# A change to a kernel

A Trainium2 kernel in raw Bass. Each change is traced through the code before it is run; then its result is given, and at the end why.

## The inputs

From the reference program:

~~~python
D_MODEL = 1024
BATCH = 1
SEQ = 1024
DEPTH = 2
DEC_BATCH = 1
DEC_SEQ = 64
PAST_LEN = 1024
CHUNK = 64
D_MIX = D_MODEL
A_WIDTH = D_MIX // 2
A_BLOCKS = 8
A_BLOCK_W = A_WIDTH // A_BLOCKS
CONV_W = 4
LRU_C = 8.0
B_HEAD_DIM = 64
B_WIDTH = D_MIX // 4
B_HEADS = B_WIDTH // B_HEAD_DIM
IDX_HEADS = 8
IDX_DIM = 32
TOPK_MAX = 256
C_HALF = 32
C_HEAD_DIM = 2 * C_HALF
C_WIDTH = D_MIX // 4
C_HEADS = C_WIDTH // C_HEAD_DIM
Q_BLOCK = 128
EPS = 1e-6
IN_SIZES = (A_WIDTH, A_WIDTH, B_WIDTH, B_WIDTH, B_WIDTH, B_WIDTH, IDX_HEADS * IDX_DIM, IDX_DIM, IDX_HEADS,
            C_WIDTH, C_WIDTH, C_WIDTH, C_WIDTH)
D_IN = sum(IN_SIZES)
kernel_name = 'hybrid_rglru_dsa_diffattn_stream_step'
~~~

The reference program's inputs, by name, type and shape:

~~~text
x_prompt: float32 [1, 1024, 1024]
x_sample: float32 [1, 64, 1024]
cache_a_conv: float32 [2, 1, 3, 512]
state_a_h: float32 [2, 1, 512]
cache_b_k: float32 [2, 1, 1024, 4, 64]
cache_b_v: float32 [2, 1, 1024, 4, 64]
cache_b_kidx: float32 [2, 1, 1024, 32]
cache_c_k: float32 [2, 1, 1024, 4, 64]
cache_c_v: float32 [2, 1, 1024, 4, 64]
norm_pre: float32 [2, 1024]
norm_post: float32 [2, 1024]
w_in: float32 [2, 1024, 3368]
w_out: float32 [2, 1024, 1024]
a_conv_w: float32 [2, 4, 512]
a_conv_b: float32 [2, 512]
a_rg_w: float32 [2, 8, 64, 64]
a_rg_b: float32 [2, 512]
a_in_w: float32 [2, 8, 64, 64]
a_in_b: float32 [2, 512]
a_lambda: float32 [2, 512]
c_lam_q1: float32 [2, 32]
c_lam_k1: float32 [2, 32]
c_lam_q2: float32 [2, 32]
c_lam_k2: float32 [2, 32]
c_subln: float32 [2, 64]
~~~

## The kernel

This version passes the check below. Parts that the changes do not touch are left out, as marked.

~~~python
import concourse.bass as bass
from concourse import mybir
from contextlib import ExitStack
DEPTH = 2
P = 128
DM = 1024
KT = DM // P
NPR, NSA = 1024, 64
N = NPR + NSA
NT = 9
SAMPLE = NT - 1
PAST = 1024
AW = 512
AJ = AW // P
TAPS = 4
AXW = (TAPS - 1) + NPR + (TAPS - 1) + NSA
ACW = AXW - (TAPS - 1)
AS0 = NPR + TAPS - 1
HB, DB = 4, 64
HC, DC = 4, 64
CHALF = 32
HI, DI = 8, 32
TOPK = 256
EPS = 1e-6
LRU_C = 8.0
BW = 256
UW = 256
BANK = 512
LOWEST = -3.4028234663852886e38
MASKED = -1e30
UNITS = ["iq", "ik", "ax0", "ax1", "cq", "bq", "ag0", "ag1", "ck", "bk", "bv", "bg", "cv", "cg"]
RING = 2
C_CONVW, C_CONVB, C_RB, C_IB, C_LAM, C_BUF, C_H0 = 0, 16, 20, 24, 28, 32, 44
C_GPRE, C_INIT, C_LAMV, C_SUB = 48, 56, 58, 58 + 4 * CHALF
C_N = C_SUB + DC
def rows(t):
    return P if t < SAMPLE else NSA
def width(t):
    return P * (t + 1) if t < SAMPLE else PAST + NSA
def pieces(w):
    return [(c, min(BANK, w - c)) for c in range(0, w, BANK)]
def even_pieces(w):
    n = -(-w // BANK)
    return [(w // n * i, BANK * i, w // n) for i in range(n)]
TOKENS = [(0, 384), (384, 384), (768, 320)]
FBANKS = 4
GATE = [(0, 364), (364, 364), (728, 363)]
TMG = [(0, 2), (2, 4), (4, 6), (6, 8), (8, 9)]
GATES_AT = [3, 5, 7, 9]
ROOT_AT = 14
SCORED = [t for t in range(NT) if width(t) > TOPK]
# ... lines 52 to 55 left out
SCW = _at
IXW = SCW // 2 + N
ORDER = [2, SAMPLE, 3, 0, 1, 4, 5, 6, 7]
BITS = 31
SPLITS = [6, 2, BITS - 8]
FIRST_PROJ = 3
BACKLOG = 4
YTR = 2
def units_of(t, kind):
    return 2 if (t, kind) == (SAMPLE, "B") else 4
ATT = [(t, kind, h) for t in ORDER for kind in "CB" for h in range(units_of(t, kind))]
NTH = [ORDER.index(t) for t, _, _ in ATT]
FIRST = [NTH.index(n) for n in range(NT)] + [len(ATT)]
FIRST_B = [FIRST[n] + 4 for n in range(NT)]
def maps_of(i):
    t, kind, _ = ATT[i]
    return 2 if kind == "C" and t != SAMPLE else 1
def last_map(n, kind):
    i = (FIRST_B[n] if kind == "C" else FIRST[n + 1]) - 1
    return ("qk", i, maps_of(i) - 1)
def schedule():
    units = ATT
    steps = []
    waiting = []
    finish = []
    def qk(i):
        return [("qk", i, m) for m in range(maps_of(i))]
    def some_proj():
        if not waiting:
            return []
        n, q = waiting.pop(0)
        return [("proj", n, q)] + ([("square", n)] if q == 3 else [])
    steps += qk(0)
    for i, (t, kind, h) in enumerate(units):
        nk = -(-width(t) // P)
        groups = [("tr", i, g) for g in range(-(-nk // 4))]
        nxt = qk(i + 1) if i + 1 < len(units) else []
        fill = []
        if i >= FIRST[ORDER.index(SAMPLE) + 1] + FIRST_PROJ and (kind == "C" or len(waiting) > BACKLOG):
            fill = some_proj()
        steps += nxt[:1]
        pv = [("pv", i - 1)] if i else []
        if len(groups) == 1:
            steps += pv
        if finish:
            steps.append(("rows", finish.pop(0)))
# ... lines 102 to 104 left out
        if len(groups) > 1:
            steps += pv
        steps += groups[1:]
        n = NTH[i]
        if i - FIRST[n] == YTR and n:
            steps.append(("ytr", n - 1))
            waiting += [(n - 1, q) for q in range(4)]
    steps.append(("pv", len(units) - 1))
    steps += [("rows", n) for n in finish]
    while waiting:
# ... lines 115 to 123 left out
    def mm(u, s, p):
        return [("mm", u, s, p, k) for k in range(KT)]
# ... lines 126 to 130 left out
    def after_piece(done):
        new = []
        if done in GATES_AT:
            j = GATES_AT.index(done)
            new += [("ga", j, g, p) for g in range(2) for p in range(3)]
        if done == ROOT_AT:
            new.append(("root",))
        return new
# ... lines 139 to 166 left out
KPIECES = [(u, s, p) for u in ("ck", "bk") for s in range(2) for p in range(len(TOKENS))]
STAGE = 384
STEPS = schedule()
FRONT = front()
STACKED = [n for n in range(NT) if ORDER[n] != SAMPLE]
PAD_C_AT = [FIRST_B[n] if ORDER[n] != SAMPLE else FIRST[n] + 1 for n in range(NT - 1)] + [None]
MAPS = [s for s in STEPS if s[0] == "qk"]
SLOT = {k: n for n, k in enumerate(MAPS)}
RINGJOB = {k: n for n, k in enumerate([("fm",) + s[1:4] if s[0] == "mm" else s for s in FRONT
                                       if s[0] in ("ga", "tm") or (s[0] == "mm" and s[4] == 0)])}
XJOB = {k: n for n, k in enumerate([s for s in FRONT if s[0] in ("xt", "iw", "iqs", "ix", "ixr")])}
UNIT_END = {u: ("fm", u, 1, 2) for u in UNITS[:10]} | {u: ("tm", u, len(TMG) - 1) for u in UNITS[10:]}
UNIT_END["ik"] = ("fm", "ik", 0, 2)
TJOB = {k: n for n, k in enumerate([s for s in STEPS if s[0] in ("tr", "ytr")])}
def groups_of(i):
    return -(-(-(-width(ATT[i][0]) // P)) // 4)
def build(nc, x0, w_in, acst, gate_w, npost, w_out, ckT, kidxT, vcache,
          y, o_k, o_ik, o_v, o_conv, o_h):
    f32, bf16, i32, u16 = mybir.dt.float32, mybir.dt.bfloat16, mybir.dt.int32, mybir.dt.uint16
    ALU = mybir.AluOpType
    ACT = mybir.ActivationFunctionType
    X = mybir.AxisListType.X
    ctx = ExitStack()
    with ctx:
        f32r = mybir.dt.float32r
        room = [nc.sbuf_base]
        def region(name, cols):
            at = (room[0] + 31) // 32 * 32
            room[0] = at + 4 * cols
            return nc.alloc_sbuf_tensor_at(name, [P, cols], f32, offset=at), at
        def rounded(name, cols, at):
            return nc.alloc_sbuf_tensor_at(name, [P, cols], f32r, offset=at)
        def sb(name, cols, dt=f32):
            at = (room[0] + 31) // 32 * 32
            room[0] = at + cols * (2 if dt == bf16 else 4)
            return nc.alloc_sbuf_tensor_at(name, [P, cols], dt, offset=at)
        r_xn, at_xn = region("r_xn", KT * N)
        r_qk, at_qk = region("r_qk", 8 * N)
        r_vg, at_vg = region("r_vg", NT * DM)
        r_ax, at_ax = region("r_ax", AJ * AXW)
        r_ag, at_ag = region("r_ag", AJ * N)
        r_ix, at_ix = region("r_ix", IXW)
        r_sc, at_sc = region("r_sc", SCW + 64)
        r_w, at_w = region("r_w", RING * KT * UW + 320)
        r_res, at_res = region("r_res", DM)
        r_q0, at_q0 = region("r_q0", DM)
        r_q1, at_q1 = region("r_q1", DM)
        cst = sb("cst", C_N)
        ident = sb("ident", P)
        diagm = sb("diagm", P, bf16)
        diag2 = sb("diag2", P, bf16)
        chunk = sb("chunk", P, bf16)
        mhalf = sb("mhalf", HC)
        selh = rounded("selh", P, (room[0] + 31) // 32 * 32)
        sell = rounded("sell", P, (room[0] + 31) // 32 * 32 + 4 * P)
        room[0] = (room[0] + 31) // 32 * 32 + 8 * P
        sm = sb("sm", 256)
        smi = sb("smi", 32, i32)
        xnT = r_xn[:, :].rearrange("p (k n) -> p k n", k=KT)
        kTc = r_xn[:, 0:4 * PAST].rearrange("p (c n) -> p c n", c=4)
        vc = r_xn[:, 4 * PAST:8 * PAST].rearrange("p (k n) -> p k n", k=8)
        wo = r_xn[:, 0:KT * DM].rearrange("p (k n) -> p k n", k=KT)
        qk = r_qk[:, :].rearrange("p (c n) -> p c n", c=8)
        QK0 = {"cq": 4, "bq": 6}
        vg = r_vg[:, :].rearrange("p (t n) -> p t n", t=NT)
        VG0 = {"bv": 0, "bg": 1, "cv": 2, "cg": 3}
        xt = [r_vg[:, t * DM:(t + 1) * DM] for t in range(NT)]
        xsq = r_qk[:, 4 * N:4 * N + DM]
        rl = [r_vg[:, b * N:(b + 1) * N] for b in range(2)]
        ac = [r_vg[:, j * ACW:(j + 1) * ACW] for j in range(AJ)]
        tw = [r_vg[:, (AJ + j) * ACW:(AJ + j + 1) * ACW] for j in range(AJ)]
        tall = r_vg[:, AJ * ACW:2 * AJ * ACW]
        ax = [r_ax[:, j * AXW:(j + 1) * AXW] for j in range(AJ)]
        yTb = [[vg[:, t, 256 + 512 * (c // 2) + P * (c % 2):256 + 512 * (c // 2) + P * (c % 2) + P]
                for t in range(NT)] for c in range(4)]
        yT4 = r_vg[:, :].rearrange("p (t a b c n) -> p t a b c n", t=NT, a=2, b=2, c=2)
        ag = r_ag[:, :].rearrange("p (j n) -> p j n", j=AJ)
        iks = rounded("iks", N, at_ix)
        ikcs = rounded("ikcs", PAST, at_ix + 4 * N)
        ikf = r_ix[:, N + PAST:2 * N + PAST]
        ikc = r_sc[:, SCW - PAST:SCW]
        iwT = r_sc[0:HI, SCW - PAST - N:SCW - PAST]
        iqs = [rounded("iqs%d" % b, HI * P, at_vg + 4 * (2 * N + b * HI * P)) for b in range(2)]
        iqp = [rounded("iq_" + b, 2 * N, at_qk + 4 * n * 2 * N) for n, b in enumerate(("hi", "lo"))]
        iq3 = [a[:, :].rearrange("p (c n) -> p c n", c=2) for a in iqp]
        iqs4 = [a[:, :].rearrange("p (g c n) -> p g c n", g=4, c=2) for a in iqs]
        kst = {"C": rounded("kst_c", 4 * N, at_qk)[:, :].rearrange("p (h n) -> p h n", h=4),
               "B": rounded("kst_b", 4 * N, at_ax)[:, :].rearrange("p (h n) -> p h n", h=4)}
        qc = [rounded("qc_" + b, 8 * P, at)[:, :].rearrange("p (g m c n) -> p g m c n", g=2, m=2, c=2)
              for b, at in (("hi", at_q0), ("lo", at_q1))]
        qb = [rounded("qb_" + b, 4 * P, at)[:, :].rearrange("p (g c n) -> p g c n", g=2, c=2)
              for b, at in (("hi", at_xn + 4 * KT * DM), ("lo", at_w + 4 * 3904))]
        kraw_st = [r_q1[:, b * STAGE:(b + 1) * STAGE] for b in range(2)]
        klo_st = [rounded("klo%d" % b, STAGE, at_q0 + 4 * b * STAGE) for b in range(2)]
        gpost = r_ix[:, SCW // 2:SCW // 2 + DM]
        xres = r_sc[:, 4 * N:4 * N + DM]
        qsc = r_res[:, 0:8 * NSA].rearrange("p (h c m n) -> p h c m n", h=2, c=2, m=2)
        qsb = r_res[:, 8 * NSA:12 * NSA].rearrange("p (c h n) -> p c h n", c=2, h=2)
        ksn = r_res[:, 12 * NSA:16 * NSA].rearrange("p (c n) -> p c n", c=4)
        ixh = r_ix[:, :].bitcast(bf16)
        unsel = {t: ixh[:, SC0[t]:SC0[t] + width(t)] for t in SCORED}
        eqs = ixh[:, SCW:SCW + N]
        eqn = r_ix[:, :].bitcast(u16)[:, SCW + N:SCW + 2 * N]
        sc = {t: r_sc[:, SC0[t]:SC0[t] + width(t)] for t in SCORED}
        ex = [r_sc[:, b * N:(b + 1) * N] for b in range(4)]
        ring = [r_w[:, b * KT * UW:(b + 1) * KT * UW].rearrange("p (k n) -> p k n", k=KT) for b in range(RING)]
        pT = [r_w[:, b * NT * P:(b + 1) * NT * P].rearrange("p (k n) -> p k n", k=NT) for b in range(2)]
        yt = [r_w[:, 2 * NT * P + b * 512:2 * NT * P + (b + 1) * 512] for b in range(2)]
        ysq = r_w[:, 2 * NT * P + 1024:2 * NT * P + 1024 + DC]
        mixsq = r_w[:, :].bitcast(bf16)[:, 2 * (2 * NT * P + 1024 + DC):2 * (2 * NT * P + 1024 + DC) + DM]
        mixsq2 = mixsq.rearrange("p (s b) -> p s b", s=2)
        wg = r_res[:, :].rearrange("p (j g n) -> p j g n", j=AJ, g=2)
        res = r_res
        res2, gpost2 = (a[:, :].rearrange("p (s b) -> p s b", s=2) for a in (r_res, gpost))
        ssx, rsx = sm[:, 0:NT], sm[:, 16:16 + NT]
        iw = sm[:, 32:32 + NT * HI].rearrange("p (t h) -> p t h", t=NT)
        cnt, need = sm[:, 104:111], sm[:, 112:119]
        sp4, nsp8 = sm[:, 124:128], sm[:, 220:224]
        spt = sm[:, 128:144].rearrange("p (a j) -> p a j", a=4)
        lams = sm[:, 144:148]
        nlam = sm[:, 148:149]
        negm = sm[:, 152:156]
        den = sm[:, 156:160]
        rden = sm[:, 160:164]
        mixc = sm[:, 164:166]
        msc, rsc = sm[:, 168:172], sm[:, 172:176]
        sso, rso = sm[:, 176:178], sm[:, 178:180]
        hl = sm[:, 184:192].rearrange("p (j g) -> p j g", j=AJ)
        cvl = sm[:, 192:216].rearrange("p (j g c) -> p j g c", j=AJ, g=2)
        lamp = sm[:, 216:217]
        v, smask, cb, kb = smi[:, 0:7], smi[:, 7:14], smi[:, 14:21], smi[:, 21:28]
        bits = sb("bits", 32, i32)
        lamjunk = r_q1[:, 0:CHALF]
        sub2 = sb("sub2", DC)
        ps = ctx.enter_context(nc.psum_tensor("ps", [P, 8 * BANK], f32))
        slot_ap = [ps[:, 0:3 * BANK], ps[:, 3 * BANK:6 * BANK]]
        tbank = ps[:, 6 * BANK:7 * BANK]
        obank = ps[:, 7 * BANK:7 * BANK + 2 * DC]
        mixb = ps[:, 2 * BANK:4 * BANK].rearrange("p (s b) -> p s b", s=2)
        SEMS = []
        def sem(name):
            s = ctx.enter_context(nc.semaphore(name))
            SEMS.append(s)
            return s
        ring_filled = [sem("ring_filled%d" % b) for b in range(FBANKS)]
        ring_drained = [sem("ring_drained%d" % b) for b in range(FBANKS)]
        x_filled = [sem("x_filled0"), sem("x_filled1")]
        x_drained = [sem("x_drained0"), sem("x_drained1")]
        filled = [sem("filled_a"), sem("filled_b")]
        drained = [sem("drained_a"), sem("drained_b")]
        t_filled, t_drained = sem("t_filled"), sem("t_drained")
        o_filled, o_drained = sem("o_filled"), sem("o_drained")
        mix_filled, mix_drained = sem("mix_filled"), sem("mix_drained")
        x_in = [sem("x_in%d" % t) for t in range(NT)]
        cst_in, wg_zero, wg_in = sem("cst_in"), sem("wg_zero"), sem("wg_in")
        w_ready = [sem("w_ready0"), sem("w_ready1")]
        ikc_in = sem("ikc_in")
        ss_ready, rs_ready, xs_ready = sem("ss_ready"), sem("rs_ready"), sem("xs_ready")
        rl_used = sem("rl_used")
        pads = sem("pads")
        conv_done, cvl_done = sem("conv_done"), sem("cvl_done")
        sp_e, sp_ready = sem("sp_e"), sem("sp_ready")
        dve_step, pool_step = sem("dve_step"), sem("pool_step")
        tanh_ready, ez_ready, ez1_ready = sem("tanh_ready"), sem("ez_ready"), sem("ez1_ready")
        ikf_ready, high_ready, kc_high, kc_low = sem("ikf_ready"), sem("high_ready"), sem("kc_high"), sem("kc_low")
        kn_low = sem("kn_low")
        qc_hi, qc_lo, qb_hi, qb_lo = sem("qc_hi"), sem("qc_lo"), sem("qb_hi"), sem("qb_lo")
        qc_in, qb_in = sem("qc_in"), sem("qb_in")
        qs_ready, qp_zero = sem("qs_ready"), sem("qp_zero")
        kraw_ready, klo_ready, ksn_ready = sem("kraw_ready"), sem("klo_ready"), sem("ksn_ready")
        k_stored = [sem("k_stored0"), sem("k_stored1")]
        klo_in = [sem("klo_in0"), sem("klo_in1")]
        decay_done, gx_done = sem("decay_done"), sem("gx_done")
        m2_ready, root_ready = sem("m2_ready"), sem("root_ready")
        u_ready, h_ready, ya_ready = sem("u_ready"), sem("h_ready"), sem("ya_ready")
        hl_ready = sem("hl_ready")
        sel_ready = sem("sel_ready")
        lam_s, lam_e, lam_ready = sem("lam_s"), sem("lam_e"), sem("lam_ready")
        negm_ready, comb_ready = sem("negm_ready"), sem("comb_ready")
        yh_ready, y_ready = sem("yh_ready"), sem("y_ready")
        yT_ready = sem("yT_ready")
        sso_ready, rso_ready, res_ready = sem("sso_ready"), sem("rso_ready"), sem("res_ready")
        xres_in = sem("xres_in")
        kc_in, wo_in, gpost_in = sem("kc_in"), sem("wo_in"), sem("gpost_in")
        stored, y_stored, ik_stored = sem("stored"), sem("y_stored"), sem("ik_stored")
        setup = ctx.enter_context(nc.semaphore("setup"))
        bits_made = ctx.enter_context(nc.semaphore("bits_made"))
        diag_made = ctx.enter_context(nc.semaphore("diag_made"))
        with nc.Block() as block:
            @block.vector
            def _(dve):
                for b in range(BITS):
                    ins = nc.vector.memset(sm[:, 224 + b:225 + b], float(2 ** (BITS - 1 - b)))
                ins.then_inc(bits_made, 1)
                dve.wait_ge(bits_made, 1)
                nc.vector.tensor_copy(bits[:, 0:BITS], sm[:, 224:224 + BITS]).then_inc(bits_made, 1)
                dve.wait_ge(setup, 4)
                idr = r_xn[:, 0:P]
                nc.vector.tensor_copy(idr, ident[:, :]).then_inc(setup, 1)
                dve.wait_ge(setup, 5)
                fold = r_xn[:, P:P + DI]
                nc.vector.tensor_tensor(fold, idr[:, 0:DI], idr[:, DI:2 * DI], ALU.add).then_inc(setup, 1)
                dve.wait_ge(setup, 6)
                nc.vector.tensor_tensor(fold, fold, idr[:, 2 * DI:3 * DI], ALU.add).then_inc(setup, 1)
                dve.wait_ge(setup, 7)
                nc.vector.tensor_tensor(fold, fold, idr[:, 3 * DI:4 * DI], ALU.add).then_inc(setup, 1)
                dve.wait_ge(setup, 8)
                for n, m in enumerate((selh, sell)):
                    nc.vector.memset(m[:, :].bitcast(f32), 0.0).then_inc(setup, 1)
                    dve.wait_ge(setup, 9 + 3 * n)
                    for g in (n, n + 2):
                        nc.vector.tensor_copy(m[:, DI * g:DI * (g + 1)], fold).then_inc(setup, 1)
            @block.gpsimd
            def _(pool):
                nc.gpsimd.memset(ident[:, :], 0.0).then_inc(setup, 1)
                nc.gpsimd.memset(diagm[:, :], 0.0).then_inc(setup, 1)
                nc.gpsimd.memset(mhalf[:, :], -0.5)
                nc.gpsimd.memset(chunk[:, :], 0.0).then_inc(setup, 1)
                pool.wait_ge(setup, 3)
                nc.gpsimd.memset(chunk[0:64, 64:128], 1.0)
                nc.gpsimd.affine_select(out=ident[:, :], in_=ident[:, :], compare_op=ALU.not_equal, fill=1.0,
                                        base=0, pattern=[[-1, P]], channel_multiplier=1).then_inc(setup, 1)
                nc.gpsimd.affine_select(out=diagm[:, :], in_=diagm[:, :], compare_op=ALU.not_equal, fill=MASKED,
                                        base=0, pattern=[[-1, P]], channel_multiplier=1).then_inc(diag_made, 1)
                nc.gpsimd.memset(diag2[:, :], 0.0).then_inc(diag_made, 1)
                pool.wait_ge(diag_made, 2)
                for h in range(2):
                    nc.gpsimd.tensor_copy(diag2[0:NSA, NSA * h:NSA * (h + 1)], diagm[0:NSA, 0:NSA])
        def on_slot(key, w=3 * BANK, r=P):
            slot = slot_ap[SLOT[key] % 2][0:r, :]
            if ATT[key[1]][0] != SAMPLE and SLOT[key] % 2:
                slot = slot[:, BANK:]
            return slot[:, 0:min(w, slot.shape[1])]
        def wait_filled(eng, key):
            n = SLOT[key]
            eng.wait_ge(filled[n % 2], n // 2 + 1)
        def wait_drained(eng, key):
            n = SLOT[key]
            eng.wait_ge(drained[n % 2], n // 2 + 1)
        def drains(ins, key):
            return ins.then_inc(drained[SLOT[key] % 2], 1)
        def on_ring(key, w=BANK, r=P):
            b = RINGJOB[key] % FBANKS
            return ps[0:r, BANK * b:BANK * b + w]
        def wait_ring_filled(eng, key):
            n = RINGJOB[key]
            eng.wait_ge(ring_filled[n % FBANKS], n // FBANKS + 1)
        def wait_ring_drained(eng, key):
            n = RINGJOB[key]
            eng.wait_ge(ring_drained[n % FBANKS], n // FBANKS + 1)
        def drains_ring(ins, key):
            return ins.then_inc(ring_drained[RINGJOB[key] % FBANKS], 1)
        def wait_unit(eng, u, s):
            for p in range(len(TOKENS)):
                wait_ring_drained(eng, ("fm", u, s, p))
        def on_x(key, w=2 * BANK, r=P):
            b = FBANKS + 2 * (XJOB[key] % 2)
            return ps[0:r, BANK * b:BANK * b + w]
        def wait_x_filled(eng, key):
            n = XJOB[key]
            eng.wait_ge(x_filled[n % 2], n // 2 + 1)
        def wait_x_drained(eng, key):
            n = XJOB[key]
            eng.wait_ge(x_drained[n % 2], n // 2 + 1)
        def drains_x(ins, key):
            return ins.then_inc(x_drained[XJOB[key] % 2], 1)
        def tokens_ready(eng):
            for key in list(RINGJOB)[-FBANKS:]:
                wait_ring_drained(eng, key)
        def sample_v(kt, kind, h):
            n = 2 * DB if kind == "B" else DB
            col = (0 if kind == "B" else BW) + n * h
            if kt < PAST // P:
                return vc[:, kt, col:col + n], P
            col = {"B": 0, "C": 2}[kind] * BW + n * h
            return vg[0:NSA, SAMPLE, col:col + n], NSA
        def evac_pT(eng, copy, i, g):
            r, w = P, width(ATT[i][0])
            eng.wait_ge(t_filled, TJOB[("tr", i, g)] + 1)
            if i >= 2 and g == 0:
                eng.wait_ge(o_filled, i - 1)
# ... lines 448 to 455 left out
        def combine(dve, link, i, f):
            t, kind, h = ATT[i]
            r, w = P, width(t)
            vec = nc.vector
# ... lines 460 to 477 left out
        def divide(dve, i, link):
            t, kind, h = ATT[i]
            n, r = NTH[i], rows(t)
            vec = nc.vector
# ... lines 482 to 504 left out
        for layer in range(DEPTH):
            x_from = y if layer else x0
            with nc.Block() as block:
                @block.sync
                def _(sp):
                    def load_x(t):
                        r0 = P * t
                        sp.dma_start(xt[t][0:rows(t), :], x_from[r0:r0 + rows(t), :]).then_inc(x_in[t], 16)
                    def load_unit(u):
                        if u >= RING:
                            wait_ring_filled(sp, UNIT_END[UNITS[u - RING]])
                        sp.dma_start(ring[u % RING], w_in[layer, u]).then_inc(w_ready[u % RING], 16)
# ... lines 517 to 548 left out
                    def cross_c(n):
                        r = rows(ORDER[n])
                        for half, ready in zip(qc, (qc_hi, qc_lo)):
                            sp.wait_ge(ready, 4 * STACKED.index(n) + 4)
                            for g in range(2):
                                for m in range(2):
                                    p0, p1 = DB * g + CHALF * m, DB * (1 - g) + CHALF * m
                                    sp.dma_start(half[p1:p1 + CHALF, g, m, :, 0:r].bitcast(f32),
                                                 half[p0:p0 + CHALF, g, m, :, 0:r].bitcast(f32))\
                                      .then_inc(qc_in, 16)
                    def cross_b(n):
                        r = rows(ORDER[n])
                        for half, ready in zip(qb, (qb_hi, qb_lo)):
                            sp.wait_ge(ready, 2 * STACKED.index(n) + 2)
                            for g in range(2):
                                sp.dma_start(half[DB * (1 - g):DB * (2 - g), g, :, 0:r].bitcast(f32),
                                             half[DB * g:DB * (g + 1), g, :, 0:r].bitcast(f32)).then_inc(qb_in, 16)
# ... lines 566 to 581 left out
                    for n, c in enumerate((0, 2)):
                        sp.dma_start(o_v[layer, n, 0:NPR].rearrange("(t p) n -> p t n", p=P),
                                     vg[:, 0:SAMPLE, c * BW:(c + 1) * BW]).then_inc(stored, 16)
                        sp.dma_start(o_v[layer, n, NPR:N], vg[0:NSA, SAMPLE, c * BW:(c + 1) * BW]).then_inc(stored, 16)
                    last = max(i for i, (t, _, _) in enumerate(ATT) if t == SAMPLE)
                    def finish(n):
                        t = ORDER[n]
                        r, r0 = rows(t), P * t
                        if n >= 1:
                            sp.wait_ge(res_ready, n)
                        sp.dma_start(xres[0:r, :], x_from[r0:r0 + r, :]).then_inc(xres_in, 16)
                    def store(n):
                        t = ORDER[n]
                        r, r0 = rows(t), P * t
                        sp.wait_ge(res_ready, n + 1)
                        sp.dma_start(y[r0:r0 + r, :], res[0:r, :]).then_inc(y_stored, 16)
# ... lines 598 to 600 left out
                    for s in STEPS:
                        if s[0] == "qk" and s[2] == 0:
                            n = NTH[s[1]]
                            if s[1] == PAD_C_AT[n] and n + 1 in STACKED:
                                cross_c(n + 1)
                            if s[1] == FIRST[n] and n in STACKED[1:]:
                                cross_b(n)
                        elif s == ("pv", last):
                            sp.wait_ge(o_filled, last + 1)
                            sp.dma_start(wo, w_out[layer]).then_inc(wo_in, 16)
# ... lines 611 to 618 left out
                def _(pool):
                    steps = [0]
                    def link(ins):
                        steps[0] += 1
                        ins.then_inc(pool_step, 1)
                        pool.wait_ge(pool_step, steps[0])
# ... lines 625 to 687 left out
                    def pad_c(n):
                        t, r = ORDER[n], rows(ORDER[n])
                        cols = slice(P * t, P * t + r)
                        if t == SAMPLE:
# ... lines 692 to 717 left out
                    def pad_b(n):
                        t, r = ORDER[n], rows(ORDER[n])
                        cols = slice(P * t, P * t + r)
                        if t == SAMPLE:
# ... lines 722 to 747 left out
                    for s in STEPS:
                        if s[0] == "qk" and s[2] == 0:
                            n = NTH[s[1]]
                            if s[1] == PAD_C_AT[n]:
                                pad_c(n + 1)
                            if s[1] == FIRST[n] and n:
                                pad_b(n)
                        if s[0] == "pv":
                            t, kind, h = ATT[s[1]]
                            if h < units_of(t, kind) - 1:
                                continue
# ... lines 759 to 775 left out
                        elif s[0] == "square":
                            n = s[1]
                            r = rows(ORDER[n])
                            b = n % 2
                            pool.wait_ge(sso_ready, n + 1)
# ... lines 781 to 784 left out
                        elif s[0] == "rows":
                            n = s[1]
                            r = rows(ORDER[n])
                            pool.wait_ge(mix_drained, n + 1)
                            pool.wait_ge(xres_in, 16 * (n + 1))
# ... lines 790 to 792 left out
                def _(act):
# ... lines 794 to 850 left out
                    def weights_out():
                        key = ("iw",)
                        wait_x_filled(act, key)
                        nc.scalar.activation(sm[:, 32:32 + SAMPLE * HI], on_x(key, SAMPLE * HI), ACT.Copy)
                        drains_x(nc.scalar.activation(sm[0:NSA, 32 + SAMPLE * HI:32 + NT * HI],
                                                      on_x(key, NT * HI)[0:NSA, SAMPLE * HI:NT * HI], ACT.Copy), key)
                    def stack_out(t, half):
                        key = ("iqs", t, half)
                        r = rows(t)
                        wait_x_filled(act, key)
                        if t in SCORED[2:] and half == 0:
                            wait_x_filled(act, ("ix", SCORED[SCORED.index(t) - 2], HI - 1))
                        src = on_x(key).rearrange("p (g n) -> p g n", g=2)[:, :, 0:2 * r]\
                            .rearrange("p g (c n) -> p g c n", c=2)
                        drains_x(nc.scalar.activation(iqs4[SCORED.index(t) % 2][:, 2 * half:2 * half + 2, :, 0:r], src,
                                                      ACT.Copy), key)
                    def relu_out(key, n):
# ... lines 868 to 878 left out
                        cn = pcs[0][2]
                        src = on_x(key, 2 * BANK, r).rearrange("p (b n) -> p b n", b=2)[:, 0:len(pcs), 0:cn]
                        dst = rl[n % 2][0:r, 0:w].rearrange("p (b n) -> p b n", b=len(pcs))
                        drains_x(nc.scalar.activation(dst, src, ACT.Relu, scale=scale), key)
# ... lines 883 to 903 left out
                    def rows_out(u, g):
                        key = ("tm", u, g)
                        t0, t1 = TMG[g]
                        wait_ring_filled(act, key)
                        if u == UNITS[10] and g == 0:
                            act.wait_ge(ya_ready, AJ)
                            act.wait_ge(hl_ready, 1)
                        r = rows(t0)
                        c = VG0[u] * BW
                        src = on_ring(key, (t1 - t0) * BW, r).rearrange("p (t n) -> p t n", n=BW)
                        fn = ACT.Silu if u[1] == "g" else ACT.Copy
                        drains_ring(nc.scalar.activation(vg[0:r, t0:t1, c:c + BW], src, fn), key)
# ... lines 916 to 935 left out
                    for s in STEPS:
                        if s[0] == "qk":
                            i, m = s[1], s[2]
                            r, w = P, width(ATT[i][0])
                            c = nmap % 4
                            act.wait_ge(negm_ready, nmap + 1)
                            if i >= 2:
                                last = TJOB[("tr", i - 2, groups_of(i - 2) - 1)]
                                act.wait_ge(t_filled, last + 1)
                            ins = nc.scalar.activation(ex[2 * (i % 2) + m][0:r, 0:w], on_slot(s, w, r), ACT.Exp,
                                                       bias=negm[0:r, c:c + 1], accum_out=den[0:r, c:c + 1])
                            drains(ins, s)
                            nmap += 1
                        elif s[0] == "tr" and ATT[s[1]][1] == "C":
                            i, g = s[1], s[2]
                            evac_pT(act, nc.scalar.copy, i, g)
                        elif s[0] == "ytr":
                            n = s[1]
                            t = ORDER[n]
                            r = rows(t)
                            act.wait_ge(t_filled, TJOB[s] + 1)
# ... lines 957 to 960 left out
                        elif s[0] == "square":
                            n = s[1]
                            r = rows(ORDER[n])
                            act.wait_ge(mix_filled, n + 1)
                            if n >= 1:
# ... lines 966 to 971 left out
                def _(dve):
                    steps = [0]
                    def link(ins):
                        steps[0] += 1
                        ins.then_inc(dve_step, 1)
                        dve.wait_ge(dve_step, steps[0])
# ... lines 978 to 987 left out
                    def scale_x(t):
                        r = rows(t)
                        dve.wait_ge(rs_ready, t + 1)
                        vec.tensor_scalar(xt[t][0:r, :], xt[t][0:r, :], rsx[0:r, t:t + 1], None,
                                          ALU.mult).then_inc(xs_ready, 1)
# ... lines 993 to 1090 left out
                    def count(bound, last_inc):
                        for c, t in enumerate(SCORED):
                            b = bound if isinstance(bound, float) else bound[0:rows(t), c:c + 1]
                            ins = vec.tensor_scalar(unsel[t][0:rows(t), :], sc[t][0:rows(t), :], b, None,
                                                    ALU.is_ge, ALU.add, accum_out=cnt[0:rows(t), c:c + 1])
                        return ins
# ... lines 1097 to 1103 left out
                    def search(first, rounds):
                        for b in range(first, first + rounds):
                            link(count(cb.bitcast(f32), None))
                            link(vec.tensor_scalar(kb, cnt, float(TOPK), float(2 ** (BITS - 1 - b)),
                                                   ALU.is_lt, ALU.mult))
                            if b + 1 < BITS:
                                link(vec.scalar_tensor_tensor(cb, kb, bits[:, b + 1:b + 2], cb,
                                                              ALU.bitwise_or, ALU.bitwise_xor))
                            else:
                                link(vec.tensor_tensor(cb, cb, kb, ALU.bitwise_xor))
# ... lines 1114 to 1155 left out
                    dve.wait_ge(lam_ready, 1)
                    first = {i: MAPS.index(("qk", i, 0)) for i in range(len(ATT))}
                    nmap = 0
                    for s in STEPS:
                        if s[0] == "qk":
                            i, m = s[1], s[2]
                            r, w = P, width(ATT[i][0])
                            c = nmap % 4
                            if m == 0 and i >= 1:
                                combine(dve, link, i - 1, first[i - 1])
                            wait_filled(dve, s)
                            if nmap >= 4:
                                wait_drained(dve, MAPS[nmap - 4])
                            vec.tensor_reduce(negm[0:r, c:c + 1], on_slot(s, w, r), X, ALU.max, negate=True)\
                               .then_inc(negm_ready, 1)
                            nmap += 1
                        elif s[0] == "tr":
                            i, g = s[1], s[2]
                            if g == 0 and i == len(ATT) - 1:
                                combine(dve, link, i, first[i])
                            if ATT[i][1] == "B":
                                evac_pT(dve, vec.tensor_copy, i, g)
                            if g == 0 and i >= 1:
                                divide(dve, i - 1, link)
                        elif s[0] == "pv" and s[1] == len(ATT) - 1:
                            divide(dve, s[1], link)
                        elif s[0] == "rows":
                            n = s[1]
                            r = rows(ORDER[n])
                            dve.wait_ge(rso_ready, n + 1)
                            if n == 0:
# ... lines 1187 to 1189 left out
                            vec.scalar_tensor_tensor(res2[0:r, :, :], mixb[0:r, :, :],
                                                            rso[0:r, n % 2:n % 2 + 1], gpost2[0:r, :, :],
                                                     ALU.mult, ALU.mult).then_inc(mix_drained, 1)
                @block.tensor
                def _(pe):
                    def wait_free(key):
                        n = SLOT[key]
                        if n >= 2:
                            pe.wait_ge(drained[n % 2], n // 2)
                    def fills(ins, key):
                        ins.then_inc(filled[SLOT[key] % 2], 1)
                    def wait_ring_free(key):
                        n = RINGJOB[key]
                        if n >= FBANKS:
                            pe.wait_ge(ring_drained[n % FBANKS], n // FBANKS)
                    def fills_ring(ins, key):
                        ins.then_inc(ring_filled[RINGJOB[key] % FBANKS], 1)
                    def wait_x_free(key):
                        n = XJOB[key]
                        if n >= 2:
                            pe.wait_ge(x_drained[n % 2], n // 2)
                    def fills_x(ins, key):
                        ins.then_inc(x_filled[XJOB[key] % 2], 1)
                    def transpose_x(t):
                        r = rows(t)
                        key = ("xt", t)
                        wait_x_free(key)
                        pe.wait_ge(xs_ready, t + 1)
                        for k in range(KT):
                            ins = nc.tensor.transpose(on_x(key)[:, P * k:P * k + r], xt[t][0:r, P * k:P * (k + 1)],
                                                      ident[0:r, 0:r])
                        fills_x(ins, key)
                    def unit_in(u):
                        n = UNITS.index(u)
                        pe.wait_ge(w_ready[n % RING], 16 * (n // RING + 1))
                        return ring[n % RING]
                    def channels(u, s, p, k):
                        key = ("fm", u, s, p)
                        w = ring[UNITS.index(u) % RING]
                        c0, cn = TOKENS[p]
                        if k == 0:
                            unit_in(u)
                            wait_ring_free(key)
                            if u == "iq":
                                t = min(3 * p + 2, SAMPLE)
                                wait_x_drained(pe, ("xt", t))
                                wait_x_drained(pe, ("xt", t - 1))
                        at = 0 if u != "ik" else DI
                        ins = nc.tensor.matmul(on_ring(key, cn), w[:, k, P * s + at:P * (s + 1) + at],
                                               xnT[:, k, c0:c0 + cn], start=(k == 0), stop=(k == KT - 1))
                        if k == KT - 1:
                            fills_ring(ins, key)
                    def head_weights():
                        key = ("iw",)
                        for p in range(len(TOKENS)):
                            wait_ring_drained(pe, ("fm", "ik", 0, p))
                        wait_x_free(key)
                        for t in range(NT):
                            ins = nc.tensor.transpose(on_x(key)[0:rows(t), HI * t:HI * (t + 1)],
                                                      iwT[:, P * t:P * t + rows(t)], ident[0:HI, 0:HI])
                        fills_x(ins, key)
                    def stack(t, half):
                        key = ("iqs", t, half)
                        r = rows(t)
                        wait_x_free(key)
                        for g in (2 * half, 2 * half + 1):
                            rg = slice(DI * g, DI * (g + 1))
                            b0 = BANK * (g % 2)
                            for n, m in enumerate((selh, sell)):
                                ins = nc.tensor.matmul(on_x(key)[:, b0:b0 + 2 * r], m[rg, :],
                                                       iq3[n][rg, :, P * t:P * t + r], start=(n == 0), stop=(n == 1))
                        fills_x(ins, key)
                    def index(t, h):
                        key = ("ix", t, h)
                        if h == 0:
                            wait_x_drained(pe, ("iqs", t, 0))
                            wait_x_drained(pe, ("iqs", t, 1))
                        wait_x_free(key)
                        q = iqs4[SCORED.index(t) % 2][:, h % 4, h // 4, :]
                        keys = iks if t < SAMPLE else ikcs
                        for c0, b0, cn in even_pieces(min(width(t), PAST)):
                            ins = nc.tensor.matmul(on_x(key)[:, b0:b0 + cn], q, keys[:, c0:c0 + cn], start=True, stop=True)
                        fills_x(ins, key)
                    def index_rest():
                        key = ("ixr",)
                        wait_x_free(key)
                        for h in range(HI):
                            q = iqs4[SCORED.index(SAMPLE) % 2][:, h % 4, h // 4, :]
                            ins = nc.tensor.matmul(on_x(key)[:, NSA * h:NSA * (h + 1)], q, iks[:, NPR:N],
                                                   start=True, stop=True)
                        fills_x(ins, key)
                    def gates(j, g, p):
                        key = ("ga", j, g, p)
                        c0, cn = GATE[p]
                        if (j, g, p) == (0, 0, 0):
                            pe.wait_ge(wg_in, 32)
                        if (g, p) == (0, 0):
                            pe.wait_ge(conv_done, j + 1)
                        wait_ring_free(key)
                        fills_ring(nc.tensor.matmul(on_ring(key, cn), wg[:, j, g, :], ac[j][:, c0:c0 + cn],
                                                    start=True, stop=True), key)
                    def token_rows(u, g):
                        key = ("tm", u, g)
                        t0, t1 = TMG[g]
                        w = unit_in(u)
                        wait_ring_free(key)
                        for t in range(t0, t1):
                            for k in range(KT):
                                ins = nc.tensor.matmul(on_ring(key)[0:rows(t), BW * (t - t0):BW * (t - t0 + 1)],
                                                       xnT[:, k, P * t:P * t + rows(t)], w[:, k, :],
                                                       start=(k == 0), stop=(k == KT - 1))
                        fills_ring(ins, key)
                    for s in FRONT:
                        if s[0] == "xt":
                            transpose_x(s[1])
                        elif s[0] == "mm":
                            channels(s[1], s[2], s[3], s[4])
                        elif s[0] == "iw":
                            head_weights()
                            pe.wait_ge(setup, 14)
                            for key in list(RINGJOB)[:2 * len(TOKENS)]:
                                wait_ring_drained(pe, key)
                            pe.wait_ge(kc_low, 1)
                            pe.wait_ge(kn_low, len(TOKENS))
                        elif s[0] == "iqs":
                            stack(s[1], s[2])
                        elif s[0] == "ix":
                            index(s[1], s[2])
                        elif s[0] == "ixr":
                            index_rest()
                        elif s[0] == "ga":
                            gates(s[1], s[2], s[3])
                        elif s[0] == "tm":
                            token_rows(s[1], s[2])
                    tokens_ready(pe)
                    for b in range(2):
                        pe.wait_ge(klo_in[b], 16 * len(KPIECES))
                    pe.wait_ge(ksn_ready, 4)
                    nqk = 0
                    seen_sample = False
                    for s in STEPS:
                        if s[0] == "qk":
                            i, m = s[1], s[2]
                            t, kind, h = ATT[i]
                            r, w = P, width(t)
                            if t == SAMPLE and not seen_sample:
                                pe.wait_ge(kc_in, 32)
                                seen_sample = True
                            wait_free(s)
                            n = NTH[i]
                            if h == 0 and m == 0:
                                if t == SAMPLE:
                                    pe.wait_ge(qs_ready, 1 if kind == "C" else 2)
                                elif kind == "C":
                                    pe.wait_ge(qc_in, 16 * 8 * (STACKED.index(n) + 1))
                                else:
                                    pe.wait_ge(qb_in, 16 * 4 * (STACKED.index(n) + 1))
                            g, c = h % 2, h // 2 if units_of(t, kind) == 4 else h
                            cc = (2 if kind == "C" else 0) + c
                            masked = unsel.get(t) if kind == "B" else None
                            if masked is not None:
                                pe.wait_ge(sel_ready, SCORED.index(t) + 1)
                            for c0, cn in pieces(w):
                                out = on_slot(s)[0:r, c0:c0 + cn]
                                diag = t < SAMPLE and c0 + cn == w and masked is None
                                more = diag or masked is not None
                                if t == SAMPLE:
                                    q = (qsc[:, g, c, :, :] if kind == "C" else qsb[:, c, :, :])\
                                        .rearrange("p a n -> p (a n)")
                                    keys = kTc[:, cc, c0:c0 + cn] if c0 < PAST else ksn[:, cc, :]
                                    ins = nc.tensor.matmul(out, q, keys, start=True, stop=not more)
                                else:
                                    for n2 in range(2):
                                        q = qc[n2][:, g, m, c, 0:r] if kind == "C" else qb[n2][:, g, c, 0:r]
                                        ins = nc.tensor.matmul(out, q, kst[kind][:, h, c0:c0 + cn], start=(n2 == 0),
                                                               stop=(n2 == 1 and not more))
                                if masked is not None:
                                    ins = nc.tensor.matmul(out, (diagm if t < SAMPLE else diag2)[:, :], masked[:, c0:c0 + cn],
                                                           start=False, stop=True)
                                elif diag:
                                    ins = nc.tensor.matmul(out[:, cn - P:cn], diagm[:, :], chunk[:, :],
                                                           start=False, stop=True)
                            fills(ins, s)
                        elif s[0] == "tr":
                            i, g = s[1], s[2]
                            r, w = P, width(ATT[i][0])
                            n = TJOB[s]
                            if n:
                                pe.wait_ge(t_drained, n)
                            if g == 0:
                                pe.wait_ge(comb_ready, i + 1)
                            for k in range(4 * g, min(4 * g + 4, -(-w // P))):
                                kn = min(P, w - P * k)
                                ins = nc.tensor.transpose(tbank[0:kn, P * (k - 4 * g):P * (k - 4 * g) + r],
                                                          ex[2 * (i % 2)][0:r, P * k:P * k + kn], ident[0:r, 0:r])
                            ins.then_inc(t_filled, 1)
                        elif s[0] == "pv":
                            i = s[1]
                            t, kind, h = ATT[i]
                            r, w = P, width(t)
                            pe.wait_ge(t_drained, TJOB[("tr", i, groups_of(i) - 1)] + 1)
                            if i:
                                pe.wait_ge(o_drained, i)
                            nk = -(-w // P)
                            for k in range(nk):
                                if t < SAMPLE:
                                    c = {"B": 0, "C": 2}[kind] * BW + DB * h
                                    vals, kn = vg[:, k, c:c + DB], P
                                else:
                                    vals, kn = sample_v(k, kind, h)
                                ins = nc.tensor.matmul(obank[0:r, 0:vals.shape[1]], pT[i % 2][0:kn, k, 0:r], vals,
                                                       start=(k == 0), stop=(k == nk - 1))
                            ins.then_inc(o_filled, 1)
                        elif s[0] == "ytr":
                            n = s[1]
                            t = ORDER[n]
                            r = rows(t)
                            pe.wait_ge(t_drained, TJOB[s])
                            pe.wait_ge(y_ready, 2 * n + 2)
                            for c in range(4):
                                ins = nc.tensor.transpose(tbank[:, P * c:P * c + r],
                                                          yt[n % 2][0:r, P * c:P * (c + 1)], ident[0:r, 0:r])
                            ins.then_inc(t_filled, 1)
                        elif s[0] == "proj":
                            n, part = s[1], s[2]
                            t = ORDER[n]
                            r = rows(t)
                            if part == 0:
                                if n:
                                    pe.wait_ge(mix_drained, n)
                                else:
                                    last = FIRST[ORDER.index(SAMPLE) + 1] - 1
                                    wait_drained(pe, ("qk", last, 0))
                                    wait_drained(pe, ("qk", last - 1, 0))
                                pe.wait_ge(t_drained, TJOB[("ytr", n)] + 1)
                            if n == 0 and part == 0:
                                pe.wait_ge(wo_in, 16)
                                pe.wait_ge(ya_ready, AJ)
                            c0, k0 = BANK * (part // 2), KT // 2 * (part % 2)
                            for k in range(k0, k0 + KT // 2):
                                yk = ag[:, k, P * t:P * t + r] if k < AJ else yTb[k - AJ][t][:, 0:r]
                                ins = nc.tensor.matmul(mixb[0:r, part // 2, :], yk, wo[:, k, c0:c0 + BANK],
                                                       start=(k == 0), stop=(k == KT - 1))
                            if part == 3:
# ... lines 1434 to 1437 left out
def kernel(x_prompt, x_sample, cache_a_conv, state_a_h, cache_b_k, cache_b_v, cache_b_kidx, cache_c_k, cache_c_v,
# ... lines 1439 to 1444 left out
    L = DEPTH
# ... lines 1446 to 1453 left out
    def cols(name):
        a, n = col[name]
        return w[..., a:a + n]
# ... lines 1457 to 1464 left out
    def channels(a, n):
        return np.asarray(a).reshape(L, n, AJ, P).transpose(0, 3, 1, 2)
# ... lines 1467 to 1478 left out
    def heads_first(a):
        return np.asarray(a).reshape(L, PAST, 2, P).transpose(0, 3, 2, 1)
# ... lines 1481 to 1496 left out
    args = [nc.dram_tensor(n, a.shape, mybir.dt.float32, kind="ExternalInput").ap() for n, a in arrays.items()]
    args += [nc.dram_tensor(n, s, mybir.dt.float32, kind="ExternalOutput").ap() for n, s in outs.items()]
# ... lines 1499 to 1507 left out
    def group(g):
        s = slice(0, NPR) if g == 0 else slice(NPR, N)
        return [c(o_conv[g]), c(o_h[g]), c(o_k[0][:, None, s]), c(o_v[0][:, None, s]), c(o_ik[:, None, s]),
                c(o_k[1][:, None, s]), c(o_v[1][:, None, s])]
    return tuple([c(y[None, 0:NPR]), c(y[None, NPR:N])] + group(0) + group(1))
~~~

## The check

Each version is built for the chip and then run in the instruction-level simulator with its race detector on. The run must end, and the outputs must be finite and agree with the reference within bounds. A version can fail by a data race, a semaphore race, a deadlock, NaN or inf, wrong values, a read of memory that it has not written, or a refusal by the build. The simulator fills memory that was never written with NaN and refuses most reads of bytes that still belong to an earlier tile. The race detector takes semaphore waits and drains, with what follows from them, as order. Queue order serves between TensorE's matmuls and transposes, except in the row-tile case below; on another engine it does not order a compute instruction's write after an earlier compute instruction's read, whatever the distance. It also counts as data races, when nothing orders them, two engines on one PSUM bank and 32-partition quadrant, reads included; two matmuls from different row tiles of one tiling mode into one bank and quadrant; and two Pool instructions in which different Q7 cores both read or both write the same 16 partitions, the cores being counted from each operand's start partition. A wait on an engine's compute instruction covers its earlier compute instructions. Most reads of SBUF or PSUM bytes last written under another tensor's name are refused, padding included.

## Change 1, to the kernel above

~~~diff
--- before.py
+++ after.py
@@ -302,6 +302,7 @@
         slot_ap = [ps[:, 0:3 * BANK], ps[:, 3 * BANK:6 * BANK]]
         tbank = ps[:, 6 * BANK:7 * BANK]
         obank = ps[:, 7 * BANK:7 * BANK + 2 * DC]
+        unread = ps[:, 2 * BANK:2 * BANK + P]
         mixb = ps[:, 2 * BANK:4 * BANK].rearrange("p (s b) -> p s b", s=2)
         SEMS = []
         def sem(name):
@@ -1325,9 +1326,17 @@
                     for b in range(2):
                         pe.wait_ge(klo_in[b], 16 * len(KPIECES))
                     pe.wait_ge(ksn_ready, 4)
-                    nqk = 0
+                    def keep_busy(n):
+                        for _ in range(n):
+                            nc.tensor.matmul(unread, diagm[:, :], chunk[:, :], start=True, stop=True)
                     seen_sample = False
                     for s in STEPS:
+                        if s[0] == "tr" and s[1] == s[2] == 0:
+                            keep_busy(60)
+                        elif s[0] == "tr" and ATT[s[1]][0] == ORDER[0]:
+                            keep_busy(4)
+                        elif s[0] == "pv" and ATT[s[1]][0] == ORDER[0]:
+                            keep_busy(6)
                         if s[0] == "qk":
                             i, m = s[1], s[2]
                             t, kind, h = ATT[i]
~~~

### Trace

1. Hunks in order.
 - Hunk 1 adds `unread = ps[:, 2 * BANK:2 * BANK + P]`: PSUM bank 2, fp32 columns 0–127 of the bank, all 128 partitions.
 - Hunk 2 removes `nqk = 0` and adds `keep_busy(n)`: n matmuls of `diagm` by `chunk` into `unread`, with no wait and no increment.
 - Same hunk, in the PE loop over `STEPS`: 60 such matmuls before `("tr", 0, 0)`, 4 before every other `tr` of tile `ORDER[0]`, 6 before every `pv` of that tile.

2. Does anything need `nqk`? No printed PE line reads it; slots come from `SLOT`. Lines 1434–1437 are left out and are not guessed at. No wait goes with the removal.

3. Are the operands legal and written? `diagm` and `chunk` are bf16 [128,128] in SBUF, and the output is 128 fp32 columns in one bank. The passing diagonal-mask step multiplies the same pair. Pool writes both in the setup block, under those names; `setup` and `diag_made` increments follow. Operands close here.

4. Who else uses bank 2? The front's ring has `FBANKS = 4`, so banks 0–3. `tokens_ready(pe)` waits for the last four ring jobs to drain, which covers bank 2 before the STEPS loop. `mixb` is banks 2–3, first written by `proj` of n = 0. `some_proj` pops only from `waiting`, which is filled after `ytr` at n ≥ 1, with i at `FIRST[n] + 2`, so after tile 2's units. The remaining user is `slot_ap[0] = ps[:, 0:3 * BANK]`.

5. First trips. `ORDER[0]` is 2 and `width(2)` = 384. `ATT` 0–3 are tile 2 kind C with two maps each, 4–7 kind B with one map each. Even slots write bank 0, columns 0–383; odd slots are shifted by `slot = slot[:, BANK:]` to bank 4. With 60 matmuls before `("tr", 0, 0)`, the scores of units 0 and 1 sit in banks 0 and 4 only. A middle trip, the `pv` of unit 3, has the same widths. Bank 2 is idle there.

6. Last trips. The schedule puts the next unit's scores ahead: `nxt = qk(i + 1)`, then `steps += nxt[:1]`. At i = 7, nk = 3 and there is one group, so `if len(groups) == 1: steps += pv` follows. The order is `("qk", 8, 0)`, `("pv", 6)`, and later `("tr", 7, 0)`. Unit 8 is (`SAMPLE`, "C", 0), since `ORDER[1]` is 8. Which slot does it get? Maps before it: 4·2 + 4·1 = 12, so `SLOT` is 12 and 12 % 2 = 0: `slot_ap[0]`, not shifted.

7. What does unit 8 write? `width(8)` = 1088, and `pieces(1088)` gives (0,512), (512,512), (1024,64). The third piece lands in bank 2, columns 0–63, on 128 partitions. `fills` then raises `filled[0]` to 7. The next PE step is `("pv", 6)`, and `ATT[6][0]` is 2, so six matmuls write bank 2, columns 0–127, at once. The `pe.wait_ge(t_drained, ...)` of that step stands after `keep_busy`.

8. Do the readers come before those writes by any wait? DVE runs `combine` for unit 7, `wait_filled(dve, s)`, i.e. `filled[0] >= 7`, then `tensor_reduce` over `on_slot(s, w, r)`, all 1088 columns. ACT follows with `Exp` on the same slot and raises `drained[0]`. PE would learn of that only through `drained[0] >= 7`, in `wait_free` of the slot-14 map, which comes later. Nothing stands between `fills` for map 12 and the six matmuls. The reads of bank 2 and these PE writes are unordered, in all four quadrants. The Trainium skill's PSUM page says two engines on one bank and quadrant must be kept apart by semaphores, because the hardware does not arbitrate.

9. Could queue order help? It orders the filler after the score matmuls, which makes matters worse: `start=True` overwrites the 64 sample-key scores with `diagm`'s product, zeros in columns 0–63 because `chunk` is zero there. So values would also be wrong. The four matmuls before `("tr", 7, 0)` precede that step's `comb_ready` wait, and hit the same bytes.

10. The `pv` of unit 7 comes after `("tr", 8, 0)`, which waits `comb_ready >= 9`; the DVE issues that combine after its reduce of unit 8. That place adds nothing worse. No added line waits on anything, so a deadlock or semaphore race has no source here.

11. Forecast: the filler before `("pv", 6)` and `("tr", 7, 0)` writes bank 2 while the DVE and ACT reads of map 12 are unordered with it. This holds on every schedule, in layer 0 already. The wrong scores would show only at the output comparison, so the data race is expected first.

Verdict before the run: it fails with a data race (chance of passing: 3 in 100).

### Result

The version failed with a data race.

~~~text
PsumBankConflict: PSUM bank conflict (core 0): DVE READ(ps) and the earlier PE WRITE(ps) both use PSUM bank 2, partitions 0-31, and nothing orders them: the earlier instruction is PE instruction #1220 and engine DVE is only synchronized with PE instructions through #1207.
Prior Instruction I-5641 :  PE Matmult out=[dt.float32@ps_set+1024:[[4096, 128], [1, 128]]] in=[dt.bfloat16@chunk_64_set:[[128, 128], [1, 128]], dt.bfloat16@diagm_62_set:[[128, 128], [1, 128]]] start_tensor_calc=True stop_tensor_calc=True tile_size=(128, 128) tile_position=(0, 0) 
Current Instruction I-3072 : DVE TensorReduce wait:S[drained_a]>=5 out=[dt.float32@sm_68_set+152:[[256, 128], [1, 1]]] in=[dt.float32@ps_set:[[4096, 128], [1, 1088]]] op=AluOpType.max axis=AxisListType.X negate=True  update:S[negm_ready]++1
~~~

## Trying a fix

Steps 7 to 9 found this. `drained_a>=5` marks map 12's reduce of 1088 columns; #1207 is its last score matmul. Matmul #1220 writes `unread`, `ps+1024`, bank 2. The filler needs a bank holding no unread scores: bank 3 until map 13, then drained bank 2.

~~~diff
--- before.py
+++ after.py
@@ -303,5 +303,5 @@
         tbank = ps[:, 6 * BANK:7 * BANK]
         obank = ps[:, 7 * BANK:7 * BANK + 2 * DC]
-        unread = ps[:, 2 * BANK:2 * BANK + P]
+        unread = [ps[:, BANK * b:BANK * b + P] for b in (3, 2)]
         mixb = ps[:, 2 * BANK:4 * BANK].rearrange("p (s b) -> p s b", s=2)
         SEMS = []
@@ -1327,7 +1327,7 @@
                         pe.wait_ge(klo_in[b], 16 * len(KPIECES))
                     pe.wait_ge(ksn_ready, 4)
-                    def keep_busy(n):
+                    def keep_busy(n, b=0):
                         for _ in range(n):
-                            nc.tensor.matmul(unread, diagm[:, :], chunk[:, :], start=True, stop=True)
+                            nc.tensor.matmul(unread[b], diagm[:, :], chunk[:, :], start=True, stop=True)
                     seen_sample = False
                     for s in STEPS:
@@ -1337,5 +1337,9 @@
                             keep_busy(4)
                         elif s[0] == "pv" and ATT[s[1]][0] == ORDER[0]:
-                            keep_busy(6)
+                            if s[1] + 1 == FIRST[1]:
+                                wait_drained(pe, ("qk", FIRST[1], 0))
+                                keep_busy(6, 1)
+                            else:
+                                keep_busy(6)
                         if s[0] == "qk":
                             i, m = s[1], s[2]
~~~

Tile 2's maps and map 12 leave bank 3 alone, and `tokens_ready` has drained it. Map 13 fills it before `("pv", 7)`, so that filler takes bank 2 after `drained[0] >= 7`; map 14 overwrites it later. The new wait needs only map 12's `Exp`, which does not depend on `("pv", 7)`, so a deadlock is unlikely. The left-out schedule lines are the remaining risk. Chance of passing: 92 in 100.

The patched version passed the check.

The run confirms that the bank choice and the new wait together pass; the patched version was not run on a chip. It cures the fault, and every filler stays. Whether the filler of `("pv", 7)` needs the new wait, given the `comb_ready` wait that step 10 names, no run shows. The forecast's "map 14 overwrites it later" is too wide: 1088 columns reach only columns 0–63 of bank 2, so 64–127 keep the filler's data, unread.

## Why change 1 failed

The rule is the message's and that of the Trainium skill's PSUM page: two engines on one bank and quadrant need an order. Before the change, PE's next write to bank 2 after map 12 was map 14, behind `drained[0] >= 7` in `wait_free`; the fillers before `("pv", 6)` and `("tr", 7, 0)` had no wait that covers map 12's readers. The page measures wrong reads and error 1004 for overlapping accesses, so a chip would be exposed to harm.

The trace in hindsight. The forecast was right; steps 6 to 8 decided it, and the result confirms slot and bank.

Step 8 is false in "only through `drained[0] >= 7`": `("tr", 8, 0)` waits `comb_ready >= 9` before the slot-14 map, and DVE issues the reduce of unit 8 before that combine. Step 10 itself uses this wait.

Step 9 overstates "so values would also be wrong": the overwrite reaches a reader only if the filler lands before it; if the reads come first, the values are intact. No run shows it.

Step 6's place for `("tr", 7, 0)` and step 10's for `("tr", 8, 0)` rest on the left-out schedule lines, and step 10 also on the left-out body of `combine`; the correction of step 8 leans on the same lines. The patched version does not lean on step 10, since it waits for map 12's drain before the filler of `("pv", 7)`.

To carry over. When filler matmuls without waits are added on a PSUM bank taken to be idle, find every step that fills that bank, those issued ahead included, here the next tile's wider score map, and check that each filler is ordered after the readers of the last fill before it.
